# A change to a kernel

A Trainium2 kernel in raw Bass. Each change is traced through the code before it is run; then its result is given, and at the end why.

## The inputs

From the reference program:

~~~python
D_MODEL = 1024
BATCH = 1
SEQ = 256
DEPTH = 2
HEAD_DIM = 64
RET_HEADS = (3 * D_MODEL // 8) // HEAD_DIM
MOBA_HEADS = (3 * D_MODEL // 8) // HEAD_DIM
CONV_GROUPS = (D_MODEL // 4) // HEAD_DIM
RET_WIDTH = RET_HEADS * HEAD_DIM
MOBA_WIDTH = MOBA_HEADS * HEAD_DIM
CONV_WIDTH = CONV_GROUPS * HEAD_DIM
MIX_WIDTH = RET_WIDTH + MOBA_WIDTH + CONV_WIDTH
IN_WIDTH = 4 * RET_WIDTH + 3 * MOBA_WIDTH + 2 * CONV_WIDTH
D_FF = ((8 * D_MODEL // 3 + 255) // 256) * 256
RET_CHUNK = 256
RET_ROT_BASE = 10000.0
MOBA_BLOCK = 256
MOBA_TOPK = 3
MOBA_QBLOCK = 128
ROPE_THETA = 500000.0
ROPE_DIMS = HEAD_DIM // 4
CONV_KERNEL = 31
FFN_RES_WEIGHT = 0.5
EPS = 1e-6
PAD_MULT = 256
ROPE_DIM = HEAD_DIM // 4
Q_BLOCK = 128
NEG_INF = -1e30
RMS_EPS = 1e-6
NSA_HEADS = 4
NSA_CMP_LEN = 32
NSA_CMP_STRIDE = 16
NSA_CMP_HIDDEN = 128
NSA_SEL_LEN = 64
NSA_SEL_TOPK = 16
NSA_WINDOW = 512
NSA_FORCE_SCORE = 1e4
DIL_PATTERNS = ((128, 1), (512, 4), (2048, 16))
DIL_HEADS_PER_GROUP = 2
def setup_inputs(seed=0):
    out = dict(first_inputs(seed))
    for name, value in second_inputs(seed + 1).items():
        if name != "x":
            out[name + "_2"] = value
    return out
def setup_inputs(seed=0):
    import zlib
    import numpy as np
    out = dict(_drawn_inputs(seed))
    spreads = {}
    factors = {'ffn1_norm': 3.795,
     'conv_b': 2.842,
     'conv_ln_g': 5.642,
     'conv_ln_b': 6.081,
     'ffn2_norm': 5.314,
     'final_norm': 2.775,
     'norm_g_2': 3.057,
     'nsa_cmp_pe_2': 7.726}
    for name, (base, spread) in spreads.items():
        noise = np.random.default_rng([zlib.crc32(name.encode()), seed]).standard_normal(out[name].shape)
        drawn = base * np.exp(spread * noise) if base else spread * noise
        out[name] = jnp.asarray(drawn.astype(out[name].dtype))
    for name, factor in factors.items():
        out[name] = (out[name] * factor).astype(out[name].dtype)
    return out
~~~

## The kernel

This version passes the check below. Parts that the changes do not touch are left out, as marked.

~~~python
import concourse.bass as bass
from concourse import mybir
import numpy as np
from contextlib import ExitStack
F32 = mybir.dt.float32
F32R = mybir.dt.float32r
I32 = mybir.dt.int32
ALU = mybir.AluOpType
ACT = mybir.ActivationFunctionType
AX = mybir.AxisListType
P = 128
D = 1024
FF = 2816
S = 256
# ... lines 15 to 19 left out
    at, out = 0, {}
# ... lines 21 to 76 left out
NH = 5
# ... lines 78 to 96 left out
class Weights:
# ... lines 98 to 124 left out
        self.landed, sums = [], [0] * NR
# ... lines 126 to 128 left out
    def gemm(self, label, W, K, c0, w):
        nk = 4 if w > 256 else 8
        for k0 in range(0, K, nk):
            n = min(nk, K - k0)
# ... lines 133 to 145 left out
    def ffn(self, label, Wg, g0, Wu, f0, Wd, ada):
        u0 = len(self.units)
# ... lines 148 to 155 left out
        self.ada(ada, u0 + 4, len(self.units) - 6)
# ... lines 157 to 165 left out
    def mix2(self, l, ada):
# ... lines 167 to 172 left out
        tiles = [(A[("br_w_nsa_2", "br_w_dil_2", "br_w_fox_2")[b]][l], k, h) for h in range(2) for b, k in BR]
# ... lines 174 to 177 left out
        for two in (((0, 0, 4),), ((1, 0, 2), (0, 4, 2)), ((0, 6, 2), (1, 2, 2)), ((1, 4, 4),)):
            at, src = 0, []
            for h, k, n in two:
# ... lines 181 to 184 left out
class Memory:
    def __init__(self, nc, ctx):
# ... lines 187 to 192 left out
        self.ident, self.ones, self.tri, self.phalf = C("ident"), C("ones"), C("tri"), C("phalf")
# ... lines 194 to 201 left out
        sb, at = self.sb, self.at
        self.x_at = self.top
        self.x = sb("x", [P, 2, D])
        self.xh = sb("xh", [P, 8, S], F32R)
        self.xl = sb("xl", [P, 8, S], F32R)
# ... lines 207 to 217 left out
        self.gaB = [sb(f"gaB{i}", [P, D]) for i in range(2)]
# ... lines 219 to 221 left out
        self.Gc = [sb(f"Gc{i}", [P, 8]) for i in range(3)]
        self.ssq = sb("ssq", [P, 8])
        self.ms = sb("ms", [P, 8])
        self.rr = sb("rr", [P, 4])
        self.top += (self.x_at - self.top) % 512
        u0 = self.top
        self.hTh = sb("hTh", [P, 22, S], F32R)
        self.hTl = sb("hTl", [P, 22, S], F32R)
        self.sg = [sb(f"sg{i}", [P, 512]) for i in range(2)]
        self.xg = at("xg", [P, 2, D], F32, self.top)
        self.hb = [[sb(f"hb{i}{t}", [P, 512]) for t in range(2)] for i in range(2)]
        rows = self.top + 8192 + 2048 + 1024
        self.vT = sb("vT", [P, 8, S])
        self.junk = sb("junk", [P, 512])
        self.dg = sb("dg", [P, S])
        self.acc = [sb(f"acc{i}", [P, 512]) for i in range(2)]
        self.ach = sb("ach", [P, 512], F32R)
        self.acl = sb("acl", [P, 512], F32R)
        self.top = u0
        self.zt = [sb(f"zt{i}", [P, 2, 512]) for i in range(2)]
        self.dup = at("dup", [P, 2, 4, 128], F32, self.top)
        self.fb, self.fa = at("fb", [P, S], F32, u0), at("fa", [P, 3, S], F32, u0 + 1024)
        self.pt = [sb(f"pt{i}", [P, 768]) for i in range(2)]
        self.ptT = [sb(f"ptT{i}", [P, 768]) for i in range(2)]
        ym_at = self.top
        self.ym = sb("ym", [P, 2, D])
        self.pTc = at("pTc", [P, S], F32, ym_at)
        self.vbd = at("vbd", [P, S], F32, ym_at + 1024)
        self.nh, self.nl = (at(n, [P, 2, S], F32R, ym_at + o) for n, o in (("nh", 2048), ("nl", 4096)))
        self.dh, self.dl = (at(n, [P, 1, S], F32R, ym_at + o) for n, o in (("dh", 6144), ("dl", 7168)))
        self.small = sb("small", [P, 256])
        m0 = self.top
        self.yh = at("yh", [P, 8, S], F32R, u0)
        self.yl = at("yl", [P, 8, S], F32R, u0 + 8192)
        self.rv = sb("rv", [P, 2, 384])
        self.rg = sb("rg", [P, 2, 384])
        self.qk = {n: sb("T" + n, [P, 3, S]) for n in ("rq", "rk")}
        self.cacc = sb("cacc", [P, 2, S])
# ... lines 260 to 262 left out
        self.qk.update((n, sb("T" + n, [P, 3, S])) for n in ("mq", "mk"))
        self.rt1 = [sb(f"rt1{i}", [P, 2, 192]) for i in range(4)]
        self.upad = sb("upad", [P, 2, 288])
        self.y1h, self.y1l = (sb(n, [P, 8, S], F32R) for n in ("y1h", "y1l"))
        self.top = m0
        self.w1b = [at(f"w1b{i}", [P, 2048], F32, m0 + 8192 * i) for i in range(2)]
        self.gts = sb("gts", [P, 2, 3, D])
        self.fh, self.fl = (at(n, [P, 3, S], F32R, self.top + o) for n, o in (("fh", 0), ("fl", 3072)))
        self.qk.update((n, sb("T" + n, [P, 3, S])) for n in ("dq", "dk", "fq", "fk"))
        self.qn = sb("qn", [P, 2, S])
        self.kd = sb("kd", [P, 4, S])
# ... lines 274 to 289 left out
        self.two = [ctx.enter_context(nc.psum_tensor(n, [P, 1024], F32)) for n in ("ps01", "ps23", "s45", "ps67")]
        self.s45 = self.two[2]
        self.ps = [self.two[b // 2][:, 512 * (b % 2):512 * (b % 2) + 512] for b in range(8)]
    def at(self, name, shape, dt, at):
        return self.nc.alloc_sbuf_tensor_at(name, shape, dt, offset=at)
    def sb(self, name, shape, dt=F32):
        t = self.at(name, shape, dt, self.top)
        n = 4
        for s in shape[1:]:
            n *= s
        self.top += (n + 31) // 32 * 32
        self.end = max(self.end, self.top)
        return t
class Sem:
    def __init__(self, handle, engine):
        self.handle, self.engine, self.n, self.at = handle, engine, 0, {}
class Landed:
    def __init__(self, handle):
        self.handle, self.engine, self.n = handle, None, 0
class Signals:
    def __init__(self, sem):
        self.sub, self.turned, self.prod = (Sem(sem(n), "PE") for n in ("s_sub", "s_turned", "s_prod"))
        self.hi, self.act = (Sem(sem(n), "ACT") for n in ("s_hi", "s_act"))
        self.lo, self.vec = (Sem(sem(n), "DVE") for n in ("s_lo", "s_vec"))
# ... lines 314 to 325 left out
class Group(list):
    def __init__(self, steps, pairs=(), out=None, c=(0, S), compressed=None):
        super().__init__(steps)
        self.pairs, self.out, self.c, self.compressed, self.done = pairs, out, c, compressed, None
class Order:
    engine = None
    def __init__(self, k, e, count):
# ... lines 333 to 336 left out
        self.free = [None] * 8
        self.tbank, self.ring4 = 6, 0
        self.reduces, self.reduced, self.ada, self.to_split = [], -1, {}, []
        self.xr = {(t, h): (self.s.x[t], 16) for t in range(2) for h in range(2)}
        self.sq, self.junk, self.rr_at = {}, None, None
        self.x_hi, self.x_lo, self.v_at = {}, {}, {}
        self.sg_free, self.up_at, self.hb_free, self.h_at = [None, None], {}, {}, {}
        self.xg_at, self.sqg = {}, {}
        self.pt_free, self.ptT_free, self.zt_free = [None, None], [[None, None], [None, None]], [None, None]
        self.rt_free, self.gab_free, self.col_free = None, [None, None], [None, None, None]
        self.jobs, self.posts = [], []
        self.foxb_free, self.x_sum = None, None
        self.set_up, self.transfers = False, 0
        self.half = None
        self.depth = FFN_DEPTH
    def new(self, sem, name):
        self.ids[name] = self.ids.get(name, 0) + 1
        return sem, (name, self.ids[name])
    def wait_ge(self, *events):
        for ev in events:
            if ev is None or self.count:
                continue
            sem, key = ev
            if sem.engine is None:
                value, at, who = key, key, sem
            else:
                (value, at), who = sem.at[key], sem.engine
            if self.seen.get(who, 0) < at:
                self.e.wait_ge(sem.handle, value)
                self.seen[who] = at
    def then_inc(self, ins, event):
        sem, key = event
        ins.then_inc(sem.handle, 1)
        self.place += 1
        if self.count:
            assert key not in sem.at, key
            sem.n += 1
            sem.at[key] = (sem.n, self.place)
# ... lines 375 to 384 left out
    def ahead(self, n=None, behind=None):
        n = self.depth[0] if n is None else n
        behind = self.depth[1] if behind is None else behind
# ... lines 388 to 396 left out
    def make(self):
# ... lines 398 to 412 left out
        for k in range(k0, k0 + nk):
            kk = 4 * un["half"] + k
            if kk == 0 and self.reduced < q - 2:
                self.flush()
            self.mac(q, kk, u, k)
            if kk == 0:
                self.bias_row(q + 2, (self.s.vec, ("mac", q, 0)))
        if last:
            self.load(u + NR, (self.s.vec, ("mac", q, kk)))
        if kk == 7:
# ... lines 423 to 429 left out
    def lower(self, pool=False):
# ... lines 431 to 434 left out
        else:
            self.lo_at[j] = (self.s.lo, j)
# ... lines 437 to 447 left out
    def mac(self, q, kk, u, k):
# ... lines 449 to 468 left out
        self.free[b] = (self.s.vec, ("modsum", q)) if i in (2, 3) else done
# ... lines 470 to 496 left out
        self.free[b] = (self.s.vec, ("cols2", "cols3", "posf")[i])
# ... lines 498 to 507 left out
    def square(self, t, h):
        done = self.new(self.s.act, "sq")
        self.square_part(t, h, done)
        self.sq[t, h] = self.junk = done
    def square_part(self, t, h, done):
        pass
    def row_scale(self, t=0, n=2):
        done = self.new(self.s.pow, "rr")
        self.scale_part(t, n, self.new(self.s.vec, "ms"), done)
        self.rr_at = done
# ... lines 518 to 523 left out
    def prep_new(self, h, bb):
        return [(4 * h + 2 * n, bb[n], self.new(self.s.turned, "x")) for n in bb]
    def prep_turn(self, h, bb):
        p = self.prep_new(h, bb)
# ... lines 528 to 532 left out
        for k, b, tk in p:
# ... lines 534 to 539 left out
        for k, b, tk in p:
# ... lines 541 to 543 left out
    def x_lo_plain(self, k, b, nx, hi, done):
        pass
    def enter(self, nx):
# ... lines 547 to 550 left out
        for h in range(2):
            for t in range(2):
                self.square(t, h)
        self.row_scale()
    def leave(self, nx, bb):
        p0, p1 = self.prep_new(0, {1: self.next_t()}), self.prep_new(1, dict(enumerate(bb)))
# ... lines 557 to 561 left out
        self.square(1, 1)
        self.row_scale()
    def normed(self, t, nx):
        if nx[0] == "mod":
            self.row_scale(t, 1)
        elif nx[2] is None:
            self.row_scale(t, 1)
            for h in range(2):
                self.xr[t, h] = (self.s.vec if t and h == 0 else self.s.act, ("final", t, h))
            self.last_norm(t)
            self.store(t)
        else:
            summed, self.rr_at = self.new(self.s.vec, "ms"), self.new(self.s.pow, "rr")
            self.scale_two(t, summed, self.rr_at)
    def gain_x(self, n, t, h):
        self.xg_at[t, h] = self.new(self.s.vec, "xg")
        self.gain_x_part(n, t, h, self.xg_at[t, h])
        if t and h:
            self.gab_free[1 - n] = self.xg_at[t, h]
# ... lines 581 to 592 left out
    def between(self):
        for t in range(2):
            done = self.new(self.s.vec, "between")
            self.between_part(t, done)
            self.xr[t, 0] = self.xr[t, 1] = done
        self.hb_free[-2] = self.hb_free[-1] = done
    def between_part(self, t, done):
        pass
    def turn_scaled(self, s, t, at, two=False):
        tk = {b: self.new(self.s.turned, "v") for b, _ in at}
        self.diagonal(s, t, two)
        self.scaled_part(s, t, at, tk, two)
        return at, tk
    def diagonal(self, s, t, two):
        pass
    def scaled_part(self, s, t, bb, tk, two):
        pass
    def shifted_v(self, s, t, p, v):
        b, o = v[0][p]
        self.free[b] = (self.s.act if p < 2 else self.s.vec, ("v", s, t, p))
        self.shifted_v_part(s, t, p, b, o, v[1][b])
    def shifted_v_part(self, s, t, p, b, o, tk):
        pass
    def shifted_hi(self, s, t, p, v):
        b, o = v[0][p]
        self.shifted_hi_part(s, t, p, b, o, v[1][b])
        for k in (2 * p, 2 * p + 1):
            self.x_hi[k] = (self.s.act, ("shh", s, t, p))
    def shifted_hi_part(self, s, t, p, b, o, tk):
        pass
    def shifted_lo(self, s, t, p):
        done = (self.s.vec, ("shl", s, t, p))
        self.shifted_lo_part(s, t, p)
        for k in (2 * p, 2 * p + 1):
            self.x_lo[k] = done
        self.col_free[s % 3] = done
    def shifted_lo_part(self, s, t, p):
        pass
    def skewed(self, label, banks):
# ... lines 632 to 635 left out
        b0, b1 = self.next_t(), self.next_t()
        two = nx[0] == "final"
        v0 = self.turn_scaled(s, 0, ((b0, 0), (4, 0), (b1, 0), (b1, 256)), two)
        if two:
# ... lines 640 to 642 left out
            self.shifted_v(s, 0, 2, v0)
            self.shifted_hi(s, 0, 0, v0)
            self.square(1, 1)
            self.shifted_hi(s, 0, 1, v0)
            self.square_g(1, 1)
            self.shifted_hi(s, 0, 2, v0)
        else:
            add_1(lambda: self.shifted_v(s, 0, 2, v0))
            for p in range(3):
                self.shifted_hi(s, 0, p, v0)
            self.square(1, 1)
        while self.later:
            self.lower(pool=not two)
        self.shifted_v(s, 0, 3, v0)
        self.shifted_hi(s, 0, 3, v0)
        self.normed(1, nx)
        self.shifted_v(s, 0, 0, v0)
        self.shifted_v(s, 0, 1, v0)
        js = [self.take(label) for _ in range(4)]
        x = {k: (s, 0, k // 2) for k in range(8)}
        self.first_hi(js, banks[0], x)
        self.shifted_lo(s, 0, 2)
        if two:
            self.shifted_lo(s, 0, 3)
            self.first_lo(js, banks[0], x, (2, 3), False)
        v1 = self.turn_scaled(s, 1, ((5, 0), (5, 256), (b0, 0), (b0, 256)), two)
        for p in (0, 1) if two else (0, 1, 3):
            self.shifted_lo(s, 0, p)
        self.first_lo(js, banks[0], x, (0, 1) if two else range(4), True)
        for p in range(2):
            self.shifted_hi(s, 1, p, v1)
            self.shifted_v(s, 1, p, v1)
            self.shifted_v(s, 1, 2 + p, v1)
            self.shifted_lo(s, 1, p)
        for p in (2, 3):
            self.shifted_hi(s, 1, p, v1)
            self.shifted_lo(s, 1, p)
        self.first_rest(js, banks[1])
        self.ahead()
        if two:
            self.between()
        return self.s.sub, js[-1][0]
    def first_hi(self, js, b, x):
        pass
    def first_lo(self, js, b, x, which, end):
        pass
    def first_rest(self, js, b):
        pass
    def add_x(self, t, h, b, tok, ga, between=lambda: None):
        done = self.new(self.s.vec, "x")
        if isinstance(ga, tuple):
            gained = self.new(self.s.vec, "gained")
            self.gain_part(t, h, b, tok, ga[0], gained)
            tok = gained
            self.gab_free[ga[0] % 2] = gained
        between()
        self.add_part(t, h, b, tok, ga, done)
        self.free[b] = self.xr[t, h] = done
    def gain_part(self, t, h, b, tok, s, done):
        pass
    def add_part(self, t, h, b, tok, ga, done):
        pass
    def into_x(self, label, banks2, X, K, ready, ga, nx, hook, start=None, td=None):
        plain, turned, p = nx[0] == "plain", False, None
        for h in range(2):
            b, k = start[h] if start else (banks2(), 0)
            end = K if h == 0 else max(k, K - (4 if plain else 2 * TAIL))
            while k < end:
                n, td = self.gemm_sub(label, b, X, k, K, ready)
                k += n
                hook(h, k)
                if h == 1 and k == 4 and plain:
                    self.prep(0, nx)
                    turned = True
            if h == 0:
                b0 = b
                if isinstance(ga, tuple):
                    self.need_ada(ga[0], 6)
                if start and not plain:
                    self.ahead(5, 0)
                for t in range(2):
                    self.add_x(t, h, b[t], td, ga)
                    if nx[0] == "final":
                        self.gain_x(nx[1], t, 0)
                for t in range(2):
                    self.square(t, 0)
                    if nx[0] == "final" and nx[2] is not None:
                        self.square_g(t, 0)
        if not plain and nx[-1] is not None:
            self.need_ada(nx[-1], 4)
        self.split_sums()
        self.flush()
        two = [self.take(label) for _ in range((K - k) // 2)]
        self.ahead(3 if plain else 2, 0)
        first, last = (self.s.prod, ("tail", two[0][0])), (self.s.sub, two[-1][0])
        self.x_sum = last
        self.tail(0, two, b[0], X, k, K, ready)
        if plain and not turned:
            p = self.prep_turn(0, {0: self.next_t()})
        self.add_x(0, 1, b[0], first, ga)
        if p:
            self.prep_hi(p, nx)
        if nx[0] == "final":
            self.gain_x(nx[1], 0, 1)
        self.square(0, 1)
        if nx[0] == "final" and nx[2] is not None:
            self.square_g(0, 1)
        self.tail(1, two, b[1], X, k, K, ready)
        if plain:
            self.add_x(1, 1, b[1], last, ga)
            if p:
                self.prep_lo(p, nx)
            self.leave(nx, b0)
            return
        self.normed(0, nx)
        def add_1(between=lambda: None):
            self.add_x(1, 1, b[1], last, ga, between)
        if nx[-1] is not None:
# ... lines 761 to 764 left out
        self.square(1, 1)
        self.normed(1, nx)
    def tail(self, t, two, b, X, k, K, ready):
        pass
    def ffn(self, label, s, nx):
        ring = [0]
        self.depth = FFN_DEPTH
        def banks():
# ... lines 773 to 775 left out
        def whole(label, b):
            k = 0
            while k < 8:
                n, td = self.gemm_sub(label, b, self.k.X, k, 8, self.XW)
# ... lines 780 to 783 left out
            return td
        rs = s is None
        for c in range(6):
            if c < 5:
                bg, bu = banks(), banks()
# ... lines 789 to 812 left out
            else:
                bg = bu = banks()
# ... lines 815 to 829 left out
        self.into_x(label + "d", banks, self.k.H, 22, lambda k: (self.h_at[k // 2], None), None if rs else (s,), nx, hook)
# ... lines 831 to 923 left out
        tk, th, tl = self.new(self.s.prod, "value"), self.new(self.s.act, "yh"), self.new(self.s.vec, "yl")
# ... lines 925 to 931 left out
        self.free[7] = group.done = tl
# ... lines 933 to 943 left out
        st.by_act, st.po, st.halves, st.runs = False, 0, (0,), ((0, 2, 0, 0, 0), (2, 1, P, 0, 1))
# ... lines 945 to 965 left out
        tk, th, tl = self.new(self.s.turned, "y"), self.new(self.s.act, "y"), self.new(self.s.vec, "y")
        self.y_part(k, after, pos, dst, b, tk, th, tl)
        self.free[b] = tl
# ... lines 969 to 971 left out
    def turn_heads(self, z, nb, dst, after, scale=1.0):
        out = []
        for b0 in range(0, nb, 2):
# ... lines 975 to 1000 left out
    def heads_out(self, dst, zi, after, scale=1.0):
        z = self.m.zt[zi]
        d, tk = self.turn_heads(lambda i, t: z[:, t, i * P:(i + 1) * P], 3, dst, [after], scale)
        self.zt_free[zi] = tk
        return d
    def rows_out(self, dst, b, tk, w, rs, f=ACT.Copy):
# ... lines 1007 to 1013 left out
    def mix1(self, l, nx):
# ... lines 1015 to 1072 left out
        for h in range(6):
            lo = 64 * (h % 2)
# ... lines 1075 to 1197 left out
    def mix2(self, l, a, nx):
# ... lines 1199 to 1290 left out
        bb = (self.next_t(), self.next_t())
# ... lines 1292 to 1298 left out
        bb = (self.next_t(), self.next_t())
# ... lines 1300 to 1305 left out
        self.free[b] = (s.vec, ("vbd", l, 3))
# ... lines 1307 to 1316 left out
        self.free[6] = (s.act, ("cmppT", l))
        steps, groups = [], []
        for j in range(2):
            for which in range(2):
                two = []
                for h in (2 * j, 2 * j + 1):
                    lo = 64 * (h % 2)
# ... lines 1324 to 1333 left out
        for h in range(2):
            for t in range(2):
# ... lines 1336 to 1339 left out
                for g in range(3):
                    hh = 2 * g + h
                    lo = 64 * (hh % 2)
# ... lines 1343 to 1354 left out
        for h in range(6):
            lo = 64 * (h % 2)
# ... lines 1357 to 1378 left out
        banks = [(2 - last_b[0], 3 - last_b[0]), last_b, (4, 5)]
        for hf in range(2):
            for bi in range(3):
                j, hs, nk, _ = self.take("br")
                self.branch(j, hs, nk, 2 * bi, banks, yb)
# ... lines 1384 to 1387 left out
                self.merge(l, hf, bi, banks[bi][0], (s.sub, j), [gated[bi, hf, t] for t in range(2)])
                for b in banks[bi]:
# ... lines 1390 to 1418 left out
    def cmp_hidden(self, l, bb):
        pass
    def cmp_turn(self, l, bb):
# ... lines 1422 to 1432 left out
    def branch(self, j, hs, nk, kpos, banks, yb):
# ... lines 1434 to 1436 left out
    def run(self):
        def plain(o):
            return ("plain", lambda k: self.m.cols1[:, o + k:o + k + 1])
        norms = [plain(o) for o in (0, 16, 32, 8, 24, 40)] + [("mod", i) for i in range(6)]
        self.begin()
        self.free[5], self.junk = (self.s.vec, "cols1"), (self.s.act, "tables")
# ... lines 1443 to 1461 left out
class Tensor(Order):
    engine = "PE"
    def transpose(self, out, src):
        n = src.shape[0]
        return self.e.transpose(out, src, self.m.ident[0:n, 0:n])
# ... lines 1467 to 1480 left out
    def sub(self, j, hs, nk, w, banks, X, kpos, K, ready):
        m, s, e = self.m, self.s, self.e
        for k in range(nk):
            kk = kpos + k
            hi, lo = m.wh[hs][:, k * w:(k + 1) * w], m.wl[hs][:, k * w:(k + 1) * w]
            x_hi, x_lo = ready(kk)
            for t in range(2):
                o = m.ps[banks[t]][:, 0:w]
                self.wait_ge(self.lo_at[j], x_hi, self.free[banks[t]] if kk == 0 else None)
                e.matmul(o, X[0](kk, t), hi, start=kk == 0, stop=False)
                e.matmul(o, X[0](kk, t), lo, start=False, stop=False)
                self.wait_ge(x_lo)
                ins = e.matmul(o, X[1](kk, t), hi, start=False, stop=kk == K - 1)
        self.then_inc(ins, (s.sub, j))
    def tail(self, t, two, b, X, k, K, ready):
        m, s, e = self.m, self.s, self.e
        o, kk = m.ps[b], k
        for j, hs, nk, w in two:
            for i in range(nk):
                hi, lo = m.wh[hs][:, i * w:(i + 1) * w], m.wl[hs][:, i * w:(i + 1) * w]
                x_hi, x_lo = ready(kk)
                self.wait_ge(self.lo_at[j], x_hi, x_lo, self.free[b] if kk == 0 else None)
                e.matmul(o, X[0](kk, t), hi, start=kk == 0, stop=False)
                e.matmul(o, X[0](kk, t), lo, start=False, stop=False)
                ins = e.matmul(o, X[1](kk, t), hi, start=False, stop=kk == K - 1)
                kk += 1
            if t:
                self.then_inc(ins, (s.sub, j))
        if t == 0:
            self.then_inc(ins, (s.prod, ("tail", two[0][0])))
# ... lines 1511 to 1515 left out
    def turn_x(self, h, p, rows):
        m = self.m
        for t in rows:
            for k, b, tk in p:
                self.wait_ge(self.xr[t, h], self.free[b])
                for kk in range(2):
                    ins = self.transpose(m.ps[b][:, kk * 256 + t * P:kk * 256 + (t + 1) * P],
                                         m.x[:, t, (k + kk) * P:(k + kk + 1) * P])
                if t:
                    self.then_inc(ins, tk)
    def scaled_part(self, s, t, at, tk, two):
        m = self.m
        x, there = (m.xg, self.xg_at) if two else (m.x, self.xr)
        self.wait_ge(*(there[t, h] for h in range(2)), (self.s.vec, ("dg", s, t)))
        for p, (b, o) in enumerate(at):
            self.wait_ge(self.free[b])
            for k in (2 * p, 2 * p + 1):
                ins = self.e.matmul(m.ps[b][:, o:o + P], x[:, t, k * P:(k + 1) * P],
                                    m.dg[:, t * P:(t + 1) * P], start=True, stop=True)
                o += P
            if b not in [c for c, _ in at[p + 1:]]:
                self.then_inc(ins, tk[b])
    def first_hi(self, js, b, x):
        m, s, e, X = self.m, self.s, self.e, self.k.X
        o = m.ps[b]
        self.wait_ge(self.free[b])
        for i, (j, hs, nk, w) in enumerate(js):
            for n in range(nk):
                k = 2 * i + n
                self.wait_ge((s.hi, j), (s.act, ("shh",) + x[k]))
# ... lines 1546 to 1549 left out
        j, hs, nk, w = js[2]
# ... lines 1551 to 1553 left out
    def first_lo(self, js, b, x, which, end):
        m, s, e, X = self.m, self.s, self.e, self.k.X
        o = m.ps[b]
        for i in which:
            j, hs, nk, w = js[i]
            for n in range(nk):
                k = 2 * i + n
                if i == 3:
                    self.wait_ge(self.lo_at[j])
                    e.matmul(o, X[0](k, 0), m.wl[hs][:, n * w:(n + 1) * w], start=False, stop=False)
                self.wait_ge((s.vec, ("shl",) + x[k]))
                e.matmul(o, X[1](k, 0), m.wh[hs][:, n * w:(n + 1) * w], start=False, stop=end and k == 2 * which[-1] + 1)
    def first_rest(self, js, b):
        m, s, e, X = self.m, self.s, self.e, self.k.X
        o = m.ps[b]
        self.wait_ge(self.free[b])
        for i, (j, hs, nk, w) in enumerate(js):
            for n in range(nk):
                k = 2 * i + n
                hi, lo = m.wh[hs][:, n * w:(n + 1) * w], m.wl[hs][:, n * w:(n + 1) * w]
                self.wait_ge(self.x_hi[k])
                e.matmul(o, X[0](k, 1), hi, start=k == 0, stop=False)
                e.matmul(o, X[0](k, 1), lo, start=False, stop=False)
                self.wait_ge(self.x_lo[k])
                ins = e.matmul(o, X[1](k, 1), hi, start=False, stop=k == 7)
# ... lines 1579 to 1587 left out
    def score_group(self, group):
        m = self.m
        self.wait_ge(*[self.free[b] for st in group for b in st.bb], *[w for st in group for w in st.w])
        lists = []
        for st in group:
            lists.append([])
            for sgm in st.segs:
                o = st.base + sgm["o"]
                for q, k, w in sgm["parts"]:
                    lists[-1].append((m.s45[:, o:o + w], q, k, True, st.bias is None))
                    if st.bias is not None:
# ... lines 1599 to 1612 left out
    def value_group(self, group, tk):
        m, s, e = self.m, self.s, self.e
        o, fresh = m.ps[7], group.compressed is None
        self.wait_ge(self.free[7])
        if not fresh:
            j, l = group.compressed
            self.wait_ge((s.act, ("cmppT", l)), (s.vec, ("vbd", l, 3)))
            e.matmul(o[:, 0:S], m.vbd[:, j * P:(j + 1) * P], m.pTc[:, :], start=True, stop=False)
        for pair in group.pairs:
            for st in pair:
                self.wait_ge(*[st.turned[i] for i in st.turned], *st.vw)
            for r in range(len(pair[0].runs)):
                for i, st in enumerate(pair):
                    b0, n, c, pi, kb = st.runs[r]
                    ins = e.matmul(o[64 * i:64 * i + 64, c:c + n * P], st.v(pi, kb),
                                   m.ptT[st.i][:, st.po + b0 * P:st.po + (b0 + n) * P],
                                   start=fresh and r == 0, stop=pair is group.pairs[-1] and r == len(st.runs) - 1)
            fresh = False
        self.then_inc(ins, tk)
    def y_part(self, k, after, pos, dst, b, tk, th, tl):
        m = self.m
        self.wait_ge(*after, self.free[b])
        for i in range(len(k)):
            c = slice(k[i] * P, (k[i] + 1) * P)
# ... lines 1637 to 1640 left out
    def heads_part(self, z, b0, n, dst, after, scale, b, tk, r):
        m = self.m
        self.wait_ge(*after, self.free[b])
        for i in range(n):
            for t in range(2):
                ins = self.transpose(m.ps[b][:, i * 256 + t * P:i * 256 + (t + 1) * P], z(b0 + i, t))
# ... lines 1647 to 1679 left out
    def turn_kd(self, l, j, b, tk, done):
# ... lines 1681 to 1683 left out
        self.then_inc(self.transpose(m.ps[b][:, P:S], m.dup[:, 1, j, :]), tk)
# ... lines 1685 to 1688 left out
        ins = e.matmul(m.ps[b][0:76, 128:256], m.lf12[:, 1, :], m.tri[:, 0:P], start=False, stop=True)
        self.then_inc(ins, (self.s.prod, ("fsum", l)))
    def cmp_hidden(self, l, bb):
# ... lines 1692 to 1694 left out
        for kv in range(2):
            self.wait_ge((self.s.w1[kv], 16 * (l + 1)), (self.s.vec, ("blk", l, kv)), self.free[bb[kv]])
# ... lines 1697 to 1701 left out
    def cmp_turn(self, l, bb):
        m = self.m
        for kv in range(2):
            r = slice(32 * kv, 32 * kv + 15)
            self.wait_ge((self.s.act, ("hid", l, kv)), self.free[bb[kv]])
# ... lines 1707 to 1714 left out
        ins = e.matmul(m.ps[b][:, 64:128], m.ptT[0][:, 256:384], m.w2d[:, l, 2, :], start=True, stop=True)
        self.then_inc(ins, (s.prod, ("kv", l)))
    def cmp_scores(self, l, qn):
        m = self.m
        for h in (0, 2, 1, 3):
            lo, b = 64 * (h % 2), 4 + h % 2
# ... lines 1721 to 1726 left out
    def cmp_turn_p(self, l):
# ... lines 1728 to 1730 left out
        self.then_inc(self.transpose(m.ps[6][:, P:S], m.pt[0][:, P:S]), (self.s.turned, ("cmpp", l)))
    def branch(self, j, hs, nk, kpos, banks, yb):
        m, s, e, X = self.m, self.s, self.e, self.k.branches
        for k in range(nk):
            kk = kpos + k
            bi, ki = BR[kk]
            kn = (2, 1, 3)[bi]
            hi, lo = m.wh[hs][:, k * 512:(k + 1) * 512], m.wl[hs][:, k * 512:(k + 1) * 512]
            for t in range(2):
                b, c = banks[bi][t], slice(t * P, (t + 1) * P)
                self.wait_ge(self.lo_at[j], yb[kk], self.free[b] if ki == 0 else None)
# ... lines 1742 to 1745 left out
class Scalar(Order):
    engine = "ACT"
# ... lines 1748 to 1763 left out
    def split_hi(self, j, u, k0, nk, w):
# ... lines 1765 to 1767 left out
        ins = self.e.activation(m.wh[j % NH][:, 0:n], m.raw[u % NR][:, k0 * w:k0 * w + n], ACT.Copy)
        self.then_inc(ins, (s.hi, j))
# ... lines 1770 to 1781 left out
    def square_part(self, t, h, done):
        m = self.m
        self.wait_ge(self.xr[t, h], self.junk)
        self.then_inc(self.e.activation(m.junk[:, :], m.x[:, t, h * 512:(h + 1) * 512], ACT.Square, scale=1.0 / 32,
                                        accum_out=m.ssq[:, 2 * h + t:2 * h + t + 1]), done)
    def square_g_part(self, t, h, done):
        m = self.m
        self.wait_ge(self.xg_at[t, h], self.junk)
        self.then_inc(self.e.activation(m.junk[:, :], m.xg[:, t, h * 512:(h + 1) * 512], ACT.Square, scale=1.0 / 32,
                                        accum_out=m.ssq[:, 4 + 2 * h + t:5 + 2 * h + t]), done)
    def last_norm(self, t):
        m = self.m
        self.wait_ge(self.rr_at)
        for h in (1,) if t else (0, 1):
            c = slice(512 * h, 512 * h + 512)
            self.wait_ge(self.xg_at[t, h])
            self.then_inc(self.e.activation(m.x[:, t, c], m.xg[:, t, c], ACT.Copy, scale=m.rr[:, t:t + 1]),
# ... lines 1799 to 1802 left out
        for kk in range(2):
# ... lines 1804 to 1807 left out
        return self.e.activation(out, ps, ACT.Identity, scale=m.Gc[s % 3][:, k:k + 1], bias=m.shc[s % 3][:, k:k + 1])
# ... lines 1809 to 1826 left out
    def gate(self, t, b, w, tg, rs, done):
        m = self.m
        self.wait_ge(tg, self.sg_free[t], self.rr_at if rs else None)
# ... lines 1830 to 1849 left out
        ins = self.e.activation(m.ptT[st.i][:, st.po + r0 * P:st.po + (r0 + n) * P], m.ps[b][:, 0:n * P], ACT.Copy)
# ... lines 1851 to 1863 left out
    def y_part(self, k, after, pos, dst, b, tk, th, tl):
        hi = self.k.halves[dst][0][:, pos:pos + len(k), :].rearrange("p k s -> p (k s)")
        self.wait_ge(tk)
        self.then_inc(self.e.activation(hi, self.m.ps[b][:, 0:256 * len(k)], ACT.Copy), th)
    def heads_part(self, z, b0, n, dst, after, scale, b, tk, r):
        self.wait_ge(tk)
        ins = self.e.activation(dst[:, b0:b0 + n, :].rearrange("p k s -> p (k s)"), self.m.ps[b][:, 0:n * 256], ACT.Copy,
                                scale=scale)
        self.then_inc(ins, r)
    def rows_part(self, dst, b, w, tk, rs, t, f, after, done):
        m = self.m
        self.wait_ge(tk, self.rr_at if rs else None, after)
# ... lines 1876 to 1880 left out
    def glu(self, b, tk, u):
        m = self.m
        for t in range(2):
            self.wait_ge(tk, self.rr_at, self.zt_free[0])
# ... lines 1885 to 1890 left out
        ins = self.e.activation(m.upad[:, :, 30:286], m.ps[b].rearrange("p (c s) -> p c s", c=2), ACT.Copy)
# ... lines 1892 to 1937 left out
    def cmp_hidden(self, l, bb):
        m = self.m
        for kv in range(2):
            r = slice(32 * kv, 32 * kv + 15)
            self.wait_ge((self.s.prod, ("cmp1", l)), self.pt_free[kv])
            self.then_inc(self.e.activation(m.pt[kv][r, 512:640], m.ps[bb[kv]][r, 0:P], ACT.Silu), (self.s.act, ("hid", l, kv)))
    def cmp_turn(self, l, bb):
        m = self.m
        self.wait_ge((self.s.turned, ("hidT", l)))
        for kv in range(2):
            self.then_inc(self.e.activation(m.small[:, 128 + 32 * kv:143 + 32 * kv], m.ps[bb[kv]][:, 0:15], ACT.Copy),
# ... lines 1949 to 1961 left out
class Vector(Order):
    engine = "DVE"
# ... lines 1964 to 1992 left out
        ins = e.tensor_scalar(a1, a0, float(np.float32(1 / (2 * np.pi))), magic, ALU.mult, ALU.add)
        self.wait_ge(self.own(ins, "turns"))
        ins = e.tensor_scalar(a1, a1, -magic, None, ALU.add)
# ... lines 1996 to 2010 left out
    def split_lo(self, j, u, k0, nk, w):
        m, s = self.m, self.s
        n = nk * w
        hi = m.wh[j % NH][:, 0:n].bitcast(F32)
        self.wait_ge((s.hi, j))
        ins = self.e.tensor_tensor(m.wl[j % NH][:, 0:n], m.raw[u % NR][:, k0 * w:k0 * w + n], hi, ALU.subtract)
        self.then_inc(ins, (s.lo, j))
    def mac(self, q, kk, u, k):
        m, s = self.m, self.s
        a = m.acc[q % 2][:, :]
        self.wait_ge((s.raw[u % NR], self.k.w.landed[u]), (s.act, "condT"),
                     (s.vec, ("mac", q, kk - 1)) if kk else (s.bias[q % 2], 16 * (q // 2 + 1)))
        ins = self.e.scalar_tensor_tensor(out=a, in0=m.raw[u % NR][:, k * 512:k * 512 + 512], scalar=m.condT[:, kk:kk + 1],
                                          in1=a if kk else m.bt[q % 2][:, :], op0=ALU.mult, op1=ALU.add)
        self.then_inc(ins, (s.vec, ("mac", q, kk)))
# ... lines 2026 to 2030 left out
    def keep_mod(self, q, s, i, b, done):
# ... lines 2032 to 2037 left out
        ins = e.tensor_tensor(v, v, m.ident.unsqueeze(1).broadcast_to([P, 4, P]), ALU.mult)
# ... lines 2039 to 2053 left out
    def x_lo_plain(self, k, b, nx, hi, done):
        m = self.m
        self.wait_ge(hi)
        for kk in range(2):
            ins = self.e.scalar_tensor_tensor(out=m.xl[:, k + kk, :], in0=m.ps[b][:, kk * 256:(kk + 1) * 256],
                                              scalar=nx[1](k + kk), in1=m.xh[:, k + kk, :].bitcast(F32),
                                              op0=ALU.mult, op1=ALU.subtract)
        self.then_inc(ins, done)
    def gain_x_part(self, n, t, h, done):
        m, c = self.m, slice(512 * h, 512 * h + 512)
        self.wait_ge(self.xr[t, h], (self.s.gain, 16 * (n + 1)), self.hb_free.get(4), self.hb_free.get(5))
        self.then_inc(self.e.tensor_tensor(m.xg[:, t, c], m.x[:, t, c], m.gaB[1 - n][:, c], ALU.mult), done)
# ... lines 2066 to 2069 left out
        ins = e.scalar_tensor_tensor(out=a, in0=q[:, t:t + 1], scalar=EPS, in1=q[:, 2 + t:3 + t], op0=ALU.add, op1=ALU.add)
        self.wait_ge(self.own(ins, "ms"), self.sqg[t, 0])
        ins = e.scalar_tensor_tensor(out=b, in0=a, scalar=EPS, in1=q[:, 4 + t:5 + t], op0=ALU.mult, op1=ALU.add)
        self.wait_ge(self.own(ins, "ms"), self.sqg[t, 1])
        self.then_inc(e.tensor_tensor(b, b, q[:, 6 + t:7 + t], ALU.add), summed)
    def last_norm(self, t):
        m = self.m
        if t:
            self.wait_ge(self.rr_at)
            self.then_inc(self.e.tensor_scalar(m.x[:, t, 0:512], m.xg[:, t, 0:512], m.rr[:, t:t + 1], None, ALU.mult),
                          (self.s.vec, ("final", t, 0)))
    def between_part(self, t, done):
        m = self.m
        self.wait_ge(self.rr_at)
        self.then_inc(self.e.tensor_scalar(m.x[:, t, :], m.xg[:, t, :], m.rr[:, t:t + 1], None, ALU.mult), done)
    def diagonal(self, s, t, two):
        m = self.m
        self.wait_ge(self.rr_at)
        r = m.rr[:, 2 + t:3 + t] if two else m.rr[:, t:t + 1]
        ins = self.e.tensor_scalar(m.dg[:, t * P:(t + 1) * P], m.ident, r, None, ALU.mult)
        self.then_inc(ins, (self.s.vec, ("dg", s, t)))
    def shifted_v_part(self, s, t, p, b, o, tk):
        m, e = self.m, self.e
        if p < 2:
            return
        self.wait_ge(tk, self.ada[s][3])
        for i in range(2):
            k = 2 * p + i
            ins = e.tensor_scalar(m.vT[:, k, t * P:(t + 1) * P], m.ps[b][:, o + i * P:o + (i + 1) * P],
                                  m.Gc[s % 3][:, k:k + 1], m.shc[s % 3][:, k:k + 1], ALU.mult, ALU.add)
        self.then_inc(ins, (self.s.vec, ("v", s, t, p)))
    def shifted_lo_part(self, s, t, p):
        m, e, c = self.m, self.e, slice(t * P, (t + 1) * P)
        self.wait_ge((self.s.act if p < 2 else self.s.vec, ("v", s, t, p)), (self.s.act, ("shh", s, t, p)))
        v, hi, lo = (a[:, 2 * p:2 * p + 2, c] for a in (m.vT, m.xh, m.xl))
        self.then_inc(e.tensor_tensor(lo, v, hi.bitcast(F32), ALU.subtract), (self.s.vec, ("shl", s, t, p)))
# ... lines 2106 to 2109 left out
    def add_part(self, t, h, b, tok, ga, done):
        m, e = self.m, self.e
        xs = m.x[:, t, h * 512:(h + 1) * 512]
        self.wait_ge(tok)
        if ga is None:
            ins = e.scalar_tensor_tensor(out=xs, in0=m.ps[b], scalar=0.5, in1=xs, op0=ALU.mult, op1=ALU.add)
        else:
            ins = e.tensor_tensor(xs, m.ps[b], xs, ALU.add)
# ... lines 2118 to 2129 left out
    def h_part(self, c, i, b, tk, th, tl):
        m = self.m
        k = 4 * c + i
        hi, lo = (a[:, k:k + 2, :].rearrange("p k s -> p (k s)") for a in (m.hTh, m.hTl))
        self.wait_ge(th)
        self.then_inc(self.e.tensor_tensor(lo, m.ps[b], hi.bitcast(F32), ALU.subtract), tl)
# ... lines 2136 to 2150 left out
    def norm_part(self, st):
# ... lines 2152 to 2156 left out
        if st.gate is not None:
# ... lines 2158 to 2162 left out
    def value_out(self, group, tk, th, tl):
        c = slice(group.c[0], group.c[0] + group.c[1])
        hi, lo = group.out
        self.wait_ge(th)
        self.then_inc(self.e.tensor_tensor(lo[:, c], self.m.ps[7][:, c], hi[:, c].bitcast(F32), ALU.subtract), tl)
    def y_part(self, k, after, pos, dst, b, tk, th, tl):
        hi, lo = (a[:, pos:pos + len(k), :].rearrange("p k s -> p (k s)") for a in self.k.halves[dst])
        self.wait_ge(th)
        self.then_inc(self.e.tensor_tensor(lo, self.m.ps[b][:, 0:256 * len(k)], hi.bitcast(F32), ALU.subtract), tl)
# ... lines 2172 to 2247 left out
        ins = e.tensor_reduce(sm0.rearrange("p (t h) -> p t h", t=2), q.rearrange("p t (h e) -> p t h e", e=64), AX.X, ALU.add)
# ... lines 2249 to 2256 left out
        ins = e.tensor_tensor(g, g, y, ALU.mult)
        self.wait_ge(self.own(ins, "gated"), (s.pow, ("retrr", l, j)))
        ins = e.tensor_tensor(q.rearrange("p t (h e) -> p t h e", e=64), g.rearrange("p t (h e) -> p t h e", e=64),
                              sm2.rearrange("p (t h) -> p t h", t=2).unsqueeze(3).broadcast_to([P, 2, 2, 64]), ALU.mult)
# ... lines 2261 to 2280 left out
        ins = e.tensor_scalar(lf, lf, 0.0, None, ALU.min)
        both = [a.unsqueeze(2).broadcast_to([P, 2, 2, 6]) for a in (lf, ab)]
# ... lines 2283 to 2305 left out
    def cmp_turn(self, l, bb):
# ... lines 2307 to 2311 left out
    def cmp_kv(self, l, b):
# ... lines 2313 to 2316 left out
        for h in range(4):
            r = slice(32 * h, 32 * h + 32)
# ... lines 2319 to 2352 left out
    def merge(self, l, hf, bi, b, tk, gate):
        m, s, e = self.m, self.s, self.e
        c = slice(512 * hf, 512 * hf + 512)
# ... lines 2356 to 2358 left out
        self.then_inc(e.tensor_tensor(g[bi], m.two[b // 2][:, :].rearrange("p (t c) -> p t c", t=2), g[bi], ALU.mult), done)
# ... lines 2360 to 2362 left out
        elif bi == 2:
            self.wait_ge(done)
            self.then_inc(e.tensor_tensor(g[0], g[0], g[2], ALU.add), (s.vec, ("merged", l, hf)))
class Pool(Order):
    engine = "POOL"
    def split_lo_pool(self, j, u, k0, nk, w):
        m, s = self.m, self.s
        n = nk * w
        hi = m.wh[j % NH][:, 0:n].bitcast(F32)
        self.wait_ge((s.hi, j))
        ins = self.e.tensor_tensor(m.wl[j % NH][:, 0:n], m.raw[u % NR][:, k0 * w:k0 * w + n], hi, ALU.subtract)
        self.then_inc(ins, (s.plo, j))
    def scale_part(self, t, n, summed, done):
        m = self.m
        self.wait_ge(summed, (self.s.cst0, 16))
        ins = self.e.tensor_tensor(m.rr[:, t:t + n], m.ms[:, t:t + n], m.phalf[:, 0:1].broadcast_to([P, n]), ALU.pow)
        self.then_inc(ins, done)
    def scale_two(self, t, summed, done):
        m = self.m
# ... lines 2382 to 2394 left out
        ins = self.e.tensor_tensor(sm2, sm1, m.phalf[:, 0:1].broadcast_to([P, 4]), ALU.pow)
        self.then_inc(ins, (s.pow, ("retrr", l, j)))
class Sync(Order):
    engine = "SP"
# ... lines 2399 to 2465 left out
    def store(self, t):
        for h in range(2):
            c = slice(512 * h, 512 * h + 512)
            self.wait_ge(self.xr[t, h])
# ... lines 2470 to 2472 left out
class Kernel:
# ... lines 2474 to 2479 left out
        self.X, self.Y, self.Y1, self.H = (self.parts(*self.halves[n]) for n in ("x", "y", "y1", "h"))
# ... lines 2481 to 2483 left out
    def parts(self, hi, lo):
        return (lambda k, t: hi[:, k, t * P:(t + 1) * P]), (lambda k, t: lo[:, k, t * P:(t + 1) * P])
# ... lines 2486 to 2488 left out
        for engine in (Tensor, Scalar, Vector, Pool, Sync):
# ... lines 2490 to 2525 left out
~~~

## The check

Each version is built for the chip and then run in the instruction-level simulator with its race detector on. The run must end, and the outputs must be finite and agree with the reference within bounds. A version can fail by a data race, a semaphore race, a deadlock, NaN or inf, wrong values, a read of memory that it has not written, or a refusal by the build. The simulator fills memory that was never written with NaN and refuses most reads of bytes that still belong to an earlier tile.

## Change 1, to the kernel above

~~~diff
--- before.py
+++ after.py
@@ -1487,10 +1487,14 @@
             for t in range(2):
                 o = m.ps[banks[t]][:, 0:w]
                 self.wait_ge(self.lo_at[j], x_hi, self.free[banks[t]] if kk == 0 else None)
-                e.matmul(o, X[0](kk, t), hi, start=kk == 0, stop=False)
-                e.matmul(o, X[0](kk, t), lo, start=False, stop=False)
+                a,b=slice(0,64),slice(64,128)
+                e.matmul(o, X[0](kk, t)[a], hi[a], start=kk == 0, stop=False)
+                e.matmul(o, X[0](kk, t)[b], hi[b], start=False, stop=False)
+                e.matmul(o, X[0](kk, t)[a], lo[a], start=False, stop=False)
+                e.matmul(o, X[0](kk, t)[b], lo[b], start=False, stop=False)
                 self.wait_ge(x_lo)
-                ins = e.matmul(o, X[1](kk, t), hi, start=False, stop=kk == K - 1)
+                ins = e.matmul(o, X[1](kk, t)[a], hi[a], start=False, stop=False)
+                ins = e.matmul(o, X[1](kk, t)[b], hi[b], start=False, stop=kk == K - 1)
         self.then_inc(ins, (s.sub, j))
     def tail(self, t, two, b, X, k, K, ready):
         m, s, e = self.m, self.s, self.e
~~~

### Trace

1. The diff has one hunk, in `Tensor.sub`.
 - It adds local names `a` and `b`, slices 0:64 and 64:128.
 - The hi·hi matmul becomes two, over partitions 0-63 and 64-127, both into `o`. `start` stays on the first only.
 - The hi·lo matmul becomes two in the same way.
 - The lo·hi matmul becomes two; `stop` and the last `ins` go to the second.
 - Buffers touched: `m.wh[hs]`, `m.wl[hs]`, the halves in `X`, and PSUM bank `banks[t]`, columns 0:w. Semaphores and the ring are unchanged.

2. Do the new names shadow anything? The parameters are `j, hs, nk, w, banks, X, kpos, K, ready`, and the locals are `m, s, e, k, kk, hi, lo, x_hi, x_lo, t, o, ins`. Neither `a` nor `b` is among them, and the waits use `banks[t]`. This closes.

3. Shapes. `parts` returns `hi[:, k, t * P:(t + 1) * P]`, [128, 128]; with `[a]` it is [64, 128]. `hi` is `m.wh[hs][:, k * w:(k + 1) * w]`, [128, w]; with `[a]` it is [64, w]. Both operands start at partition 0 in one call and at 64 in the other, so each pair agrees on its rows. The output is still 128 partitions by w columns, at most 512 fp32, in one bank. Every operand is SBUF and the output is PSUM. No shape fault appears.

4. Arithmetic. First trip, kk=0, t=0: `start=True` on rows 0-63 clears the bank's bits and overwrites; rows 64-127 then add, and the four later matmuls add. At a middle trip such as kk=4 all six add. At the last, kk=K-1, only the sixth has `stop=True`. In issue order the sum is the old sum, with the contraction split in two. `stop` moved from one last call to another last call. Values taken in order are right.

5. Reads before writes. The `wait_ge(self.lo_at[j], x_hi, ...)` precedes the first four calls, which read hi and lo weights and X hi. `wait_ge(x_lo)` precedes the last two, which read X lo. Nothing is read earlier than before. This closes on those two waits.

6. Completion. `self.then_inc(ins, (s.sub, j))` hangs on the last call, for rows 64-127 of t=1. The Trainium skill's tensor-engine page states that MATMULs start and end in program order, so the increment on the last one covers the rest. Each call of `sub` still makes one increment, so counts in `sem.at` are unchanged. No deadlock or semaphore fault follows.

7. Do the two halves collide in PSUM? A contraction of 64 rows starting at partition 0 occupies row tile 0, and one starting at 64 occupies the other row tile, since the row position follows the operands' start partition. The first pair is `X[0](kk, t)[a]` then `X[0](kk, t)[b]`, with no wait between them, both writing the whole of `o`: same bank, all four quadrants, same columns. The skill's PSUM page says different row tiles cannot access one PSUM bank at the same time and that software has to synchronise them. It reports a collision error at four or more fp32 columns per matmul, and silently wrong sums at one or two.

8. Could step 6's order save it? Start and end in program order do not mean one ends before the next begins. The tensor-engine page says matmuls in different row groups run concurrently, starting about 4 ns apart. With w from 140 to 512 each matmul streams far longer than that, so the windows overlap. The order that protects accumulation within one tile does not hold between row tiles.

9. Do the other adjacent pairs overlap as well? Call 2 (rows 64-127) and call 3 (rows 0-63) also alternate row tiles without a wait. Calls 3-4 and 5-6 do too; 4-5 have only `wait_ge(x_lo)`, which waits for a producer on another engine and not for PE. Across kk the sixth call is followed by the next t in another bank. So every trip of `sub` has at least three unordered pairs on one bank. Elsewhere `cmp_scores` uses `lo, b = 64 * (h % 2), 4 + h % 2`, which puts the two row positions in different banks; `sub` now does not. `value_group` splits by output partitions 64*i, which are column tiles, a permitted case.

10. Weighing. Values in program order, waits, shapes and counts hold. The fault is the pair of unordered writes from two row tiles into bank `banks[t]`, met on the first `sub` call on every schedule. The forecast is a data race of the PSUM bank kind. The remaining doubt is whether the check's detector models concurrency of row tiles; if it takes PE writes as ordered by the queue, the sums agree and the version passes.

Verdict before the run: it fails with a data race (chance of passing: 22 in 100).

### Result

The version failed with a data race.

~~~text
PsumBankConflict: PSUM bank conflict (core 0): PE WRITE(ps01) and the earlier PE WRITE(ps01) both use PSUM bank 0, partitions 0-31, and nothing orders them: the earlier instruction is PE instruction #18 and engine PE is only synchronized with PE instructions through #7. PSUM collision: two Tensor Engine matmuls from different row tiles (stationary operands at SBUF partitions 0 and 64, tiling mode 64x128) write the same PSUM bank quadrant (partitions 0-127 and 0-127) without ordering. The PE array runs different row tiles of one tiling mode concurrently; on trn2 this is NRT error 1004 (PSUM_COLLISION) at 4 or more fp32 columns per matmul and silently wrong sums at 1-2 columns.
Prior Instruction I-8725 :  PE Matmult wait:S[s_act]>=2 out=[dt.float32@ps01_set:[[1024, 128], [1, 512]]] in=[dt.float32r@wh0_57_set:[[1024, 64], [1, 512]], dt.float32r@xh_51_set:[[2048, 64], [1, 128]]] start_tensor_calc=True stop_tensor_calc=False tile_size=(64, 128) tile_position=(0, 0) 
Current Instruction I-8726 :  PE Matmult out=[dt.float32@ps01_set:[[1024, 128], [1, 512]]] in=[dt.float32r@wh0_57_set+65536:[[1024, 64], [1, 512]], dt.float32r@xh_51_set+131072:[[2048, 64], [1, 128]]] start_tensor_calc=False stop_tensor_calc=False tile_size=(64, 128) tile_position=(64, 0) 
~~~

## Trying a fix

Steps 7 to 9 already found this fault. Instructions I-8725 and I-8726 are the first two calls of `sub`, at tile positions (0, 0) and (64, 0), both writing bank 0 of `ps01`. PE is #18's engine but is synchronized only through #7, so nothing orders them.

~~~diff
--- before.py
+++ after.py
@@ -349,4 +349,5 @@
         self.set_up, self.transfers = False, 0
         self.half = None
+        self.last_sub = None
         self.depth = FFN_DEPTH
     def new(self, sem, name):
@@ -1481,20 +1482,23 @@
     def sub(self, j, hs, nk, w, banks, X, kpos, K, ready):
         m, s, e = self.m, self.s, self.e
-        for k in range(nk):
-            kk = kpos + k
-            hi, lo = m.wh[hs][:, k * w:(k + 1) * w], m.wl[hs][:, k * w:(k + 1) * w]
-            x_hi, x_lo = ready(kk)
-            for t in range(2):
-                o = m.ps[banks[t]][:, 0:w]
-                self.wait_ge(self.lo_at[j], x_hi, self.free[banks[t]] if kk == 0 else None)
-                a,b=slice(0,64),slice(64,128)
-                e.matmul(o, X[0](kk, t)[a], hi[a], start=kk == 0, stop=False)
-                e.matmul(o, X[0](kk, t)[b], hi[b], start=False, stop=False)
-                e.matmul(o, X[0](kk, t)[a], lo[a], start=False, stop=False)
-                e.matmul(o, X[0](kk, t)[b], lo[b], start=False, stop=False)
-                self.wait_ge(x_lo)
-                ins = e.matmul(o, X[1](kk, t)[a], hi[a], start=False, stop=False)
-                ins = e.matmul(o, X[1](kk, t)[b], hi[b], start=False, stop=kk == K - 1)
-        self.then_inc(ins, (s.sub, j))
+        self.wait_ge(self.last_sub)
+        for half in range(2):
+            r = slice(64 * half, 64 * half + 64)
+            for k in range(nk):
+                kk = kpos + k
+                hi, lo = m.wh[hs][:, k * w:(k + 1) * w], m.wl[hs][:, k * w:(k + 1) * w]
+                x_hi, x_lo = ready(kk)
+                for t in range(2):
+                    o = m.ps[banks[t]][:, 0:w]
+                    self.wait_ge(self.lo_at[j], x_hi, self.free[banks[t]] if kk == 0 else None)
+                    e.matmul(o, X[0](kk, t)[r], hi[r], start=kk == 0 and half == 0, stop=False)
+                    e.matmul(o, X[0](kk, t)[r], lo[r], start=False, stop=False)
+                    self.wait_ge(x_lo)
+                    ins = e.matmul(o, X[1](kk, t)[r], hi[r], start=False, stop=kk == K - 1 and half == 1)
+            if half == 0:
+                self.then_inc(ins, (s.prod, ("rows", j)))
+                self.wait_ge((s.prod, ("rows", j)))
+        self.last_sub = (s.sub, j)
+        self.then_inc(ins, self.last_sub)
     def tail(self, t, two, b, X, k, K, ready):
         m, s, e = self.m, self.s, self.e
~~~

Rows 0-63 of a call of `sub` now finish before rows 64-127 begin, through the `rows` event, and the next call waits for the last `sub` event, so each switch of row tile in a bank is ordered. Both waits name earlier PE instructions, so they cannot deadlock. The extra `s_prod` counts are registered in the counting pass. The main doubt is `tail`, whose full-height matmuls follow `sub` in one bank; the message limits the conflict to one tiling mode. Chance of passing: 82 in 100.

The patched version passed the check.

The run confirms that the check accepts the ordered halves and the full-height `tail` after them; it was not run on a chip. The patch cures the fault and keeps the split. It orders more than needed: `self.wait_ge(self.last_sub)` also holds a call that opens other banks, and t=0's second half waits for t=1's first. No run tested the two waits separately.

## Why change 1 failed

The rule that decides is in the message and in the Trainium skill's PSUM page: matmuls from different row tiles of one tiling mode must not write one bank quadrant at once, and software must order them. PE queue order does not suffice. Before the change each of the three matmuls took all 128 rows, so `sub` used no second row tile. The fault would show on a chip too: the skill reports error 1004 at 4 or more fp32 columns.

The trace in hindsight. Step 7 decided it, naming the pair on which the check stopped, and step 8 rightly refused to let program order close the case. Step 9's count of at least three holds: calls 1-2, 2-3, 3-4 and 5-6 alternate tiles with no wait. It stops at the move to the next t; on returning to the same bank at the next kk, rows 0-63 again follow rows 64-127 with no wait on PE. Its remark on `cmp_scores` rests on one printed line, the matmuls there being left out. The result settles step 10's doubt: the detector does model concurrent row tiles. The failing run stopped before the later pairs; the patched version orders them too and passes.

To carry over. When a change splits a matmul's contraction by partition range, work out the row tile from each operand's start partition; writes from two row tiles of one tiling mode into one PSUM bank quadrant need explicit ordering, which the PE queue does not give.
